# A change to a kernel

A Trainium2 kernel in raw Bass. Each change is traced through the code before it is run; then its result is given, and at the end why.

## The inputs

From the reference program:

~~~python
D_MODEL = 1024
BATCH = 1
SEQ = 512
DEPTH = 2
GRID_W = 64
CTX_LEN = 256
N_EVEN = (DEPTH + 1) // 2
N_ODD = DEPTH // 2
EPS = 1e-6
ROPE_THETA = 10000.0
CONV_K = 5
Q_BLOCK = 128
DN_HEADS = 8
DN_DK = 128
DN_DV = 128
DN_CHUNK = 64
SSD_HEADS = 16
SSD_HEAD_DIM = 64
SSD_GROUPS = 2
SSD_STATE = 128
SSD_CHUNK = 128
SSD_INNER = SSD_HEADS * SSD_HEAD_DIM
DA_HEADS = 8
DA_DIM = 64
MLA_HEADS = 8
MLA_Q_RANK = 512
MLA_KV_RANK = 256
MLA_NOPE = 128
MLA_ROPE = 64
MLA_V = 128
FFN_HIDDEN = ((8 * D_MODEL + 3 * 256 - 1) // (3 * 256)) * 256
DN_QK = DN_HEADS * DN_DK
DN_VW = DN_HEADS * DN_DV
SSD_BC = SSD_GROUPS * SSD_STATE
EV_CONV = 2 * DN_QK + DN_VW + SSD_INNER + 2 * SSD_BC
EV_GATE = DN_VW + SSD_INNER
EV_SMALL = 4 * DN_HEADS + 2 * SSD_HEADS
EV_IN = EV_CONV + EV_GATE + EV_SMALL
EV_CONV_SPLITS = [DN_QK, 2 * DN_QK, 2 * DN_QK + DN_VW, 2 * DN_QK + DN_VW + SSD_INNER, 2 * DN_QK + DN_VW + SSD_INNER + SSD_BC]
EV_MIX = DN_VW + SSD_INNER
DA_QK = DA_HEADS * 2 * DA_DIM
~~~

The reference program's inputs, by name, type and shape:

~~~text
x: float32 [1, 512, 1024]
c: float32 [1, 1024]
ctx: float32 [1, 256, 1024]
c_ctx: float32 [1024]
ada_w: float32 [2, 1024, 6144]
ada_b: float32 [2, 6144]
norm_mix: float32 [2, 1024]
norm_ffn: float32 [2, 1024]
ffn_w_in: float32 [2, 1024, 5632]
ffn_w_out: float32 [2, 2816, 1024]
ev_w_in: float32 [1, 1024, 6720]
ev_conv_w: float32 [1, 5, 4608]
ev_conv_b: float32 [1, 4608]
dn_a_log: float32 [1, 2, 8]
dn_dt_bias: float32 [1, 2, 8]
dn_norm: float32 [1, 128]
ssd_a_log: float32 [1, 2, 16]
ssd_dt_bias: float32 [1, 2, 16]
ssd_d: float32 [1, 16]
ssd_norm: float32 [1, 1024]
ev_w_out: float32 [1, 2048, 1024]
od_w_in: float32 [1, 1024, 3904]
da_q_norm: float32 [1, 64]
da_k_norm: float32 [1, 64]
da_lambda: float32 [1, 4, 64]
da_sub_norm: float32 [1, 128]
mla_q_a_norm: float32 [1, 512]
mla_w_uq: float32 [1, 512, 1536]
mla_kv_a_norm: float32 [1, 256]
mla_w_ukv: float32 [1, 256, 2048]
mla_q_norm: float32 [1, 192]
mla_k_norm: float32 [1, 192]
od_w_out: float32 [1, 2048, 1024]
~~~

## The kernel

This version passes the check below. Parts that the changes do not touch are left out, as marked.

~~~python
import math
from contextlib import ExitStack
import numpy as np
import concourse.bass as bass
from concourse import mybir
P = 128
D = 1024
KD = D // P
LAT = 512
CTX = 256
T = LAT + CTX
NT = T // P
# ... lines 13 to 96 left out
    table, slab, use, chunk = {}, 0, 0, 0
# ... lines 98 to 121 left out
SQUARED0 = {r: sum(len(SQUARED[x]) for x in range(1, r)) for r in (1, 2, 3)}
ADDED = {r: [(k, parts) for k, parts in SQUARED[r] if 0 < k < KD - 1] for r in (1, 2, 3)}
ADDED0 = {r: sum(len(ADDED[x]) for x in range(1, r)) for r in (1, 2, 3)}
SPLIT0 = {r: sum(KD - WHOLE[x] for x in range(1, r)) for r in (1, 2, 3)}
NORM_OF = {1: (0, 3, V_NFFN), 2: (1, 0, V_NMIX + 8), 3: (1, 3, V_NFFN + 8)}
SHARED = {"dn_oq": ("graw_in", 16), "out_done": ("x_in0", 16), "kr_in": ("x_in2", 16), "un_hi": ("rstd_ln", 1), "un_lo": ("rstd_done", 1), "uh0": ("sd_in0", 48), "uh1": ("sd_in1", 48), "dn_z": ("gate_exp", 4), "dn_w": ("edges", 6),
# ... lines 128 to 137 left out
          "at_x": ("un_rot", 21), "at_m": ("un_add", 21), "at_s": ("un_ss", 37), "at_r": ("un_rec", 37),
# ... lines 139 to 175 left out
def slabs(a):
    S = schedule()
    out = np.zeros((sum(n for name, (_, n, _, _) in S.items()), P, 2048), np.float32)
# ... lines 179 to 190 left out
    for layer in range(2):
        fi, fo = by_row(a["ffn_w_in"][layer]).reshape(P, KD, 2, HIDDEN), by_row(a["ffn_w_out"][layer])
        for g, n in enumerate(GROUPS):
            c0 = sum(GROUPS[:g])
# ... lines 195 to 211 left out
def ada_blocks(w):
# ... lines 213 to 217 left out
    rows = np.asarray(w).transpose(0, 2, 1).reshape(48, 2, P, D).transpose(0, 2, 1, 3)
    out = out.reshape(48, P, 2048)
    out[ADA_FIRST:] = rows[ADA_FIRST:].reshape(48 - ADA_FIRST, P, 2048)
    return out
def build(nc, a, out, scr):
# ... lines 223 to 228 left out
    def sig(name):
        name = SHARED[name][0] if name in SHARED else name
        if name not in table:
            table[name] = whole.enter_context(nc.semaphore(name))
        return table[name]
# ... lines 234 to 237 left out
    with whole:
# ... lines 239 to 256 left out
        ps = whole.enter_context(nc.psum_tensor("ps", [P, 8, 512], f32))
# ... lines 258 to 307 left out
            nsq = [tile(st, f"nsq{j}", [T]) for j in range(2)]
            nrs = tile(st, "nrs", [T])
            nmd = [tile(st, f"nmd{j}", [LAT]) for j in range(4)]
            nsl = tile(st, "nsl", [T])
        with ExitStack() as st:
            H1h, H1l = tile(st, "H1h", [KD, LAT], f32r), tile(st, "H1l", [KD, LAT], f32r)
        with ExitStack() as st:
            att = tile(st, "att", [16, LAT])
            Ah, Al = tile(st, "Ah", [16, LAT], f32r), tile(st, "Al", [16, LAT], f32r)
            asq = [tile(st, f"asq{j}", [LAT]) for j in range(2)]
            ars = [tile(st, f"ars{j}", [LAT]) for j in range(2)]
        gemm.close()
        with ExitStack() as st:
            TTs = tile(st, "TTs", [NT, 2, 4, P])
            vtok, ktok = tile(st, "vtok", [NT, 512]), tile(st, "ktok", [NT, 512])
            ATs = tile(st, "ATs", [NT, 2, 4, P])
            dv = tile(st, "dv", [4, T])
            Sall = tile(st, "Sall", [2, 4, P])
            Sst = [Sall[:, d, :, :] for d in range(2)]
            with ExitStack() as s2:
                rr = [tile(s2, f"rr{d}", [4, P]) for d in range(2)]
                vn = [tile(s2, f"vn{d}", [4, P]) for d in range(2)]
                vs = [tile(s2, f"vs{d}", [4, P]) for d in range(2)]
                to = [tile(s2, f"to{d}", [4, P]) for d in range(2)]
            KE = tile(st, "KE", [NT, 4, P])
            KEsys = tile(st, "KEsys", [BS, BS])
            bpad, bsys = tile(st, "bpad", [2, BS]), tile(st, "bsys", [2, BS])
            bsc = tile(st, "bsc", [2, BS])
            ksm, krc, kcol, qcol = (tile(st, n, [BS]) for n in ("ksm", "krc", "kcol", "qcol"))
            osum, orst = tile(st, "osum", [NT, 4]), tile(st, "orst", [NT, 4])
            dq, dk = (tile(st, f"d{n}", [4, T]) for n in "qk")
            dgg = {j: tile(st, f"dgg{j}", [2, NT, 4]) for j in (0, 2, 3, 4)}
            with ExitStack() as s3:
                rhs = [tile(s3, f"rhs{j}", [4, P]) for j in range(8)]
            with ExitStack() as s3:
                Vall = tile(s3, "Vall", [2, BS, BS])
                Wall, WT0c = tile(s3, "Wall", [BS, BS]), tile(s3, "WT0c", [BS, BS])
            with ExitStack() as s3:
                X5 = [tile(s3, f"X5{j}", [4, BS]) for j in range(NT)]
                X6 = [tile(s3, f"X6{j}", [4, 64]) for j in range(2)]
            with ExitStack() as s3:
                zbuf = tile(s3, "zbuf", [4, T])
                xjunk = tile(s3, "xjunk", [2, 4, P])
            KEc = Sall[:, :, :, :].rearrange("p d h n -> p (d h n)").rearrange("p (i s) -> p i s", s=BS)
            Bs = [banks(2 * d, 2, BS * BS).rearrange("p (i n) -> p i n", i=BS) for d in range(2)]
            Wc, WTc = (Wall[:, :, :], KEc), (WT0c[:, :, :], KEsys[:, :, :])
            dsq = TTs[:, 0:3, :, :, :].rearrange("p c d h n -> p (c d h n)").rearrange("p (h t) -> p h t", h=4)
            dout = ktok[:, :, :].rearrange("p c n -> p (c n)").rearrange("p (h t) -> p h t", h=4)
            oacc = dv[:, :, :].rearrange("p h t -> p (h t)").rearrange("p (c h n) -> p c h n", c=NT, h=4)
            R6 = dv[:, :, :].rearrange("p h t -> p (h t)")[:, 0:24 * 64].rearrange("p (s n) -> p s n", n=64)
        def place(name, kb, shape, dt=f32):
            with ExitStack() as st:
                if kb:
                    tile(st, f"{name}_at", [256 * kb])
                return tile(st, name, shape, dt)
        xtok, Btok = place("xtok", 48, [2, NT, 512]), place("Btok", 8, [2, NT, P])
        GM = [place(f"GM{j}", 80 + 4 * j, [8, P]) for j in range(3)]
        sz, szl = ([place(f"{n}{g}", 104 + 12 * g, [4, T], dt) for g in range(2)] for n, dt in (("sz", f32), ("szl", f32r)))
        srhs = [place(f"srhs{j}", 16 * (j // 4) + 2 * (j % 4), [4, P]) for j in range(8)]
        hst = [[place(f"hst{g}{d}", 36 + 4 * g + 2 * d, [512]) for d in range(2)] for g in range(2)]
        sxs = [[place(f"sxs{g}{d}", 24 + 4 * g + 2 * d, [512]) for d in range(2)] for g in range(2)]
        ssq = [place(f"ssq{j}", 140 + 2 * j, [4, P]) for j in range(2)]
        srsb = place("srs", 144, [2, P])
        srs = [srsb[:, j, :] for j in range(2)]
        ecs = [place(f"ecs{j}", 44 + 2 * j, [512]) for j in range(2)]
        cbd = place("cbd", 14, [P + NT * 32])
        cbf, dte = cbd[:, 0:P], cbd[:, P:P + NT * 32].rearrange("p (t n) -> p t n", t=NT)
        grows, heads_of = place("grows", 32, [T], f32r), place("heads_of", 72, [32 * 64], f32r)
        MhL, MhC = place("MhL", 32, [16, LAT], f32r), place("MhC", 80, [16, CTX], f32r)
        MlL, MlC = place("MlL", 64, [8, LAT], f32r), place("MlC", 96, [8, CTX], f32r)
        sx = [xT[:, 4 * g:4 * g + 4, :] for g in range(2)]
# ... lines 379 to 385 stand in the diff
        prb = [place(f"prb{j}", 120 + 6 * j, [2, T]) for j in range(3)]
        pT = [place(f"pT{j}", 109 + 2 * j, [4, P]) for j in range(4)]
        stats = place("stat", 146, [24])
        stat = [stats[:, 8 * j:8 * j + 8] for j in range(3)]
        def phase_begin(eng, k):
            for e in ("pe", "act", "dve", "pool"):
                eng.wait_ge(sig(f"{e}_phase"), k)
        def phase_end(eng, name, n=1):
            eng.drain().then_inc(sig(f"{name}_phase"), n)
        def loop(eng, n, body, first=0):
            if n - 1 > first:
                with eng.Fori(first, n - 1) as i:
                    body(i, False)
            body(n - 1, True)
        class Link:
            def __init__(self, eng, name, start=0):
                self.eng, self.sem, self.n = eng, sig(name), start
            def __call__(self, ins):
                self.n = self.n + 1
                ins.then_inc(self.sem, 1)
                self.eng.wait_ge(self.sem, self.n)
        def wide(t, k=KD, w=256):
            return t[:, 0:k * w].rearrange("p (k n) -> p k n", k=k)
        def load_slab(sp, n, i):
            w = width(n, i)
            sp.wait_ge(sig("slab_lo"), 2 * i + n + 1)
            for x in range(2):
                h = slice(x * w // 2, (x + 1) * w // 2)
                src = a["slabs"][n + 2 * i, :, h] if type(i) is int else \
                    a["slabs"][ds(2 * i + n, 1), :, h].rearrange("a p n -> p (a n)")
                sp.dma_start(raw[n % 2][:, h], src).then_inc(sig(f"slab_in{n % 2}"), 16)
        def width(n, i):
            n = n + 2 * i if type(i) is int else n
            if n == S["lat1"][0] + 3 or S["uq1"][0] <= n < S["ukv1"][0]:
                return 1024
            if S["ukv1"][0] <= n < S["out1"][0]:
                return 512
            return 256 * GROUPS[2] if any(S[f"fo{l}2"][0] <= n < S[f"fo{l}2"][0] + 4 for l in (0, 1)) else 2048
        def hi_slab(act, n, i, before=None):
            w = width(n, i)
            act.wait_ge(sig(f"slab_in{n % 2}"), 32 * i + 32 * (n // 2 + 1))
            if before is not None:
                act.wait_ge(sig("gemm_done"), before)
            nc.scalar.activation(Wh[n % 2][:, 0:w], raw[n % 2][:, 0:w], ACT.Copy).then_inc(sig("slab_hi"), 1)
        def lo_slab(pool, n, i):
            w = width(n, i)
            pool.wait_ge(sig("slab_hi"), 2 * i + n + 1)
            nc.gpsimd.tensor_tensor(Wl[n % 2][:, 0:w], raw[n % 2][:, 0:w], Wh[n % 2][:, 0:w].bitcast(f32),
                                    ALU.subtract).then_inc(sig("slab_lo"), 1)
        scr_p = scr["chunks"].rearrange("m p t -> p m t")
        vscr = scr["values"]
        mix_p = scr["mix"].rearrange("m p t -> p m t")
        def product(pe, pair, use, lhs, rhs, k, w, m=P, order=None, ready=None, cols=None, done="gemm_done", span=None):
            if use is not None:
                pe.wait_ge(sig(f"gemm_evac{pair}"), use + 1)
            for s, c in enumerate(order or range(k)):
                if span and not span[0] <= s < span[1]:
                    continue
                if ready:
                    ready(s)
                for b, at, t0, t1 in cols or ((0, 0, 0, min(w, 512)), (1, 0, 512, w)):
                    if t1 <= t0:
                        continue
                    o = ps[0:m, 2 * pair + b, at:at + t1 - t0]
                    nc.tensor.matmul(o, lhs(c)[0], rhs(c, t0, t1)[0], start=(s == 0), stop=False)
                    nc.tensor.matmul(o, lhs(c)[0], rhs(c, t0, t1)[1], start=False, stop=False)
                    last = nc.tensor.matmul(o, lhs(c)[1], rhs(c, t0, t1)[0], start=False, stop=(s == k - 1))
            return last.then_inc(sig(done), 1) if done else last
        def normed_low(eng, r, x, k):
            eng.wait_ge(sig("nq_ld"), 16 * (r - 1) + 8 * x + k + 1)
        def slab_ready(pe, n, i):
            pe.wait_ge(sig("slab_lo"), 2 * i + n + 3)
        def pe_wide(pe, name, k, hh, hl, w, ready=None, r=None):
# ... lines 459 to 537 left out
        def pe_fo_split(pe):
            n0, ns, u0, c0 = S["fo02"]
            first, n = sum(GROUPS[:2]), GROUPS[2]
# ... lines 541 to 584 left out
        def pe_ada_rows(pe, j, b, arrived):
            pe.wait_ge(sig(f"ada_in{j}"), arrived)
            pe.wait_ge(sig("ada_taken"), b + 1)
            for half in range(2):
                for x in range(4):
                    k = 4 * half + x
                    ins = nc.tensor.matmul(ps[32 * x:32 * x + 32, 4 + j, 0:256], csil[:, k, :], wide(ada[j])[:, k, :],
                                           start=(half == 0), stop=(half == 1), tile_position=(0, 32 * x))
# ... lines 593 to 668 left out
        def block32(x):
            return slice(BS * x, BS * x + BS)
        def pe_deltanet(pe, g):
            for q, c in enumerate(INTRA):
                tc = slice(c * P, (c + 1) * P)
# ... lines 674 to 689 left out
            for q, c in enumerate(INTRA):
                tc = slice(c * P, (c + 1) * P)
# ... lines 692 to 730 left out
            def far(q, c):
# ... lines 732 to 734 left out
                for h in range(4):
                    for d in range(2):
                        near, away = slice(64 * d, 64 * d + 64), slice(64 - 64 * d, 128 - 64 * d)
# ... lines 738 to 740 left out
            def corner(q, c):
# ... lines 742 to 745 left out
                for h in range(4):
                    for d in range(2):
                        near, away = slice(64 * d, 64 * d + 64), slice(64 - 64 * d, 128 - 64 * d)
# ... lines 749 to 776 left out
            for k in range(NT):
                cs = [ORDER[d][k] for d in range(2)]
                if k:
                    for bank, src, name in ((0, dk, "rec_ks"), (2, dq, "rec_qs")):
                        for d in range(2):
                            tc = slice(cs[d] * P, (cs[d] + 1) * P)
                            pe.wait_ge(sig("rec_s"), 10 * g + 2 * (k - 1) + d + 1)
                            if k > 1 and bank == 2:
                                pe.wait_ge(sig("rec_t"), 10 * g + 2 * (k - 2) + d + 1)
                            for h in range(4):
                                ins = nc.tensor.matmul(ps[:, bank + d, h * P:(h + 1) * P], src[:, h, tc], Sst[d][:, h, :],
# ... lines 788 to 847 left out
        def pe_ssd(pe):
            def turned(n):
                g, c = SITEMS[n]
                tc = slice(c * P, (c + 1) * P)
# ... lines 852 to 855 left out
                done = sum(len(x) for slot, x in SFIN.items() if slot + 1 < n - 2)
# ... lines 857 to 877 left out
            def within(n):
# ... lines 879 to 883 left out
                for h in range(8):
                    half = slice(64 * (h % 2), 64 * (h % 2) + 64)
                    ins = nc.tensor.matmul(ps[half, 4, (h // 2) * P:(h // 2 + 1) * P], xtok[:, g, c, h * 64:(h + 1) * 64],
                                           GM[n % 3][:, h, :], start=True, stop=True, tile_position=(0, 64 * (h % 2)))
                ins.then_inc(sig("sd_y"), 1)
            def read(slot, d):
# ... lines 890 to 893 left out
                tc = slice(c * P, (c + 1) * P)
                n = READS.index((g, k, d))
                pe.wait_ge(sig("ss_s"), past("ss_s") + UPDATES.index((g, k - 1, d)) + 1)
                if n:
                    name, count = read_free(slot, d)
                    pe.wait_ge(sig(name), count)
# ... lines 900 to 902 left out
            def spread(slot, d):
# ... lines 904 to 907 left out
                tc = slice(c * P, (c + 1) * P)
# ... lines 909 to 974 left out
        for first, n, w, span, gain, r in ((0, 8, LAT, 64, V_DAQ, 0), (8, 8, T, 64, V_DAK, 1), (36, 1, T, 64, V_MKR, 3),
                                           (16, 8, LAT, P, V_MQN, None), (24, 4, LAT, 64, V_MQR, 2), (28, 8, T, P, V_MKN, None)):
            for m in range(n):
                UNITS.append((first + m, w, span, gain, r, sum(x[4] is not None for x in UNITS)))
        QKV = []
        for name in ("qk1", "lat1", "dv1", "uq1", "ukv1"):
            for i in range(S[name][1]):
                for cc in range(1 if (name, i) == ("lat1", 3) else 2):
                    up = name == "ukv1"
                    m = i // 2 * 2 + cc if up else 2 * i + cc
                    kind = "rows" if name == "dv1" or up and i % 2 else "latent" if name == "lat1" and m < 6 else "unit"
                    QKV.append((name, S[name][0] + i, cc, kind, m if kind != "unit" else sum(x[3] == "unit" for x in QKV),
                                S[name][2] + i, S[name][3] + 2 * i + cc))
        SQUARES = [x for x in QKV if x[3] != "rows"]
        STORED = [x for x in QKV if x[3] != "latent"]
        ROOTS = [x for x in QKV if x[3] == "unit" or x[3] == "latent" and x[4] in (3, 5)]
        def chunk_width(x):
            return UNITS[x[4]][1] if x[3] == "unit" else T if x[3] == "rows" or x[4] >= 4 else LAT
        def latent(t, k):
            at = LAT * min(k, 4) + T * max(k - 4, 0)
            return t[:, at:at + (LAT if k < 4 else T)]
        def summed_by(eng, z):
            x = SQUARES[z]
            eng.wait_ge(sig("un_ss" if x[3] == "unit" else "la_ss"), x[4] + 1)
        def rooted_by(eng, z):
            x = ROOTS[z]
            eng.wait_ge(sig("un_root" if x[3] == "unit" else "la_root"), x[4] + 1 if x[3] == "unit" else x[4] // 2)
        def pe_chunk(pe, x):
            name, n, cc, kind, m, use, chunk = x
            k, cols = {"uq1": 4, "ukv1": 2}.get(name, KD), P if (kind, m) == ("unit", 16) else 256
            lw, ll = wide(Wh[n % 2], k, cols), wide(Wl[n % 2], k, cols)
            def tokens(c, t0, t1):
                if k == KD:
                    return Hh[:, c, t0:t1], Hl[:, c, t0:t1]
                c = c if k == 4 else c + 4
                return latent(Lh, c)[:, t0:t1], latent(Ll, c)[:, t0:t1]
            if cc == 0:
                slab_ready(pe, n, 0)
            def arrived(s):
                normed_low(pe, 2, 0, s)
                if s == 4:
                    pe_part_sum(pe, 2, 1)
            if (kind, m) == ("unit", 8):
                normed_low(pe, 2, 1, KD - 1)
            if kind != "rows":
                product(pe, cc, use, lambda c: (lw[:, c, cc * P:(cc + 1) * P], ll[:, c, cc * P:(cc + 1) * P]), tokens, k, chunk_width(x),
                        ready=arrived if chunk == S["qk1"][3] else None)
                return
            pe.wait_ge(sig(f"gemm_evac{cc}"), use + 1)
            for r in range(3):
                t = (3 * cc + r) * P
                o = ps[:, 2 * cc + r // 2, (r % 2) * 256:(r % 2) * 256 + 256]
                for c in range(k):
                    h, l = tokens(c, t, t + P)
                    nc.tensor.matmul(o, h, lw[:, c, :], start=(c == 0), stop=False)
                    nc.tensor.matmul(o, h, ll[:, c, :], start=False, stop=False)
                    ins = nc.tensor.matmul(o, l, lw[:, c, :], start=False, stop=(c == k - 1))
            ins.then_inc(sig("gemm_done"), 1)
        def pe_sums(pe, x):
            name, n, cc, kind, m, use, chunk = x
            if kind == "rows":
                return
            w, e, z = chunk_width(x), STORED.index(x) if kind == "unit" else 0, SQUARES.index(x)
            span = UNITS[m][2] if kind == "unit" else P
            pe.wait_ge(sig(f"gemm_evac{cc}"), use + 2)
            first, last = (True, True) if kind == "unit" else (m in (0, 4), m in (3, 5))
            if first:
                z = sum(ROOTS.index(y) < len(ROOTS) and QKV.index(y) < QKV.index(x) for y in ROOTS)
                if z:
                    rooted_by(pe, z - 1)
            z = SQUARES.index(x)
            for b, (t0, t1) in enumerate(((0, 512), (512, w))):
                if t1 > t0:
                    ins = nc.tensor.matmul(ps[:, 6 + b, 0:t1 - t0], ones if span == P else blk, usq[z % 2][:, t0:t1], start=first, stop=last)
            ins.then_inc(sig("un_ss" if kind == "unit" else "la_ss"), 1)
        def pe_qkv1(pe):
            pe.wait_ge(sig("ada_taken"), ADA_ROWED + 64)
            for q, x in enumerate(QKV):
                name, n, cc = x[0:3]
                if name == "uq1" and x[4] == 17:
                    pe.wait_ge(sig("la_lo"), 6)
                    pe.wait_ge(sig("la_hi"), 6)
                pe_chunk(pe, x)
# ... lines 1058 to 1063 stand in the diff
                ITEMS.append((kind, hh, x))
        def groups_of(n):
            if ITEMS[n % 12][0] == "da":
                return [[(0, kt) for kt in range(3 * j, 3 * j + 3)] for j in range(2)]
            return [[(b, kt) for kt in (2 * j, 2 * j + 1) for b in range(2)] for j in range(3)]
        def group_first(n):
            return 28 * (n // 12) + sum(len(groups_of(m)) for m in range(n % 12))
        def pe_attention(pe):
# ... lines 1072 to 1092 stand in the diff
                ins.then_inc(sig("at_s"), 1)
            def turned(i, n, j):
                g = group_first(n) + j
                if j == 0:
                    pe.wait_ge(sig("at_p"), past("at_p") + 12 * i + n + 1)
                pe.wait_ge(sig("at_pt"), past("at_pt") + 28 * i + g + 1)
                for s_, (b, kt) in enumerate(groups_of(n)[j]):
                    ins = nc.tensor.transpose(ps[:, 6, s_ * P:(s_ + 1) * P], prb[n % 3][:, b, kt * P:(kt + 1) * P], ident)
                ins.then_inc(sig("at_tr"), 1)
            def output(i, n, j):
                g, groups = group_first(n) + j, groups_of(n)
                kind, hh, x = ITEMS[n % 12]
                if j == 0:
                    pe.wait_ge(sig("at_o"), past("at_o") + 12 * i + n + 1)
                pe.wait_ge(sig("at_pt"), past("at_pt") + 28 * i + g + 2)
                v_, w = (av, P) if kind == "da" else (mv, 2 * P)
                if j == 0 and x == 0:
                    pe.wait_ge(sig(f"at_in{hh}{int(kind == 'ml')}"), 16 * (i + n // 12 + 1))
                for y in range(3 if kind == "da" else 2):
                    kt = groups[j][y][1] if kind == "da" else groups[j][2 * y][1]
                    ins = nc.tensor.matmul(ps[:, 7, 0:w], v_[hh][:, kt * P:(kt + 1) * P],
                                           pT[g % 4][:, y * w // P:(y + 1) * w // P, :], start=(kt == 0), stop=(kt == NT - 1))
                if j == len(groups) - 1:
                    ins.then_inc(sig("at_pv"), 1)
            def turn(i, first, last):
                for n in range(12):
                    if not (last and n == 11):
                        scores(i, n + 1)
                    if first and n == 0:
                        continue
                    m = n - 1 if n else 11
                    k = i if n else i - 1
                    for j in range(len(groups_of(m))):
                        turned(k, m, j)
                        if j:
                            output(k, m, j - 1)
                        elif not (first and n == 1):
                            before = (m - 1) % 12
                            output(k if m else k - 1, before, len(groups_of(before)) - 1)
            for cc in range(2):
                pe.wait_ge(sig(f"gemm_evac{cc}"), S["out1"][2] + 1)
            pe.wait_ge(sig("un_sin"), 21)
            scores(0, 0)
            turn(0, True, False)
            with pe.Fori(1, 3) as i:
                turn(i, False, False)
            turn(3, False, True)
            for j in range(3):
                turned(3, 11, j)
                if j:
                    output(3, 11, j - 1)
                else:
                    output(3, 10, len(groups_of(10)) - 1)
            output(3, 11, 2)
        def pe_ffn(pe, layer, w):
            hh, hl = (H1h, H1l) if layer else (Hh, Hl)
            for grp, n in enumerate(GROUPS):
                pe_wide(pe, f"fi{layer}{grp}", KD, hh, hl, w, r=None if grp else 2 * layer + 1)
                first = 22 * layer + sum(GROUPS[:grp])
                if (layer, grp) == (0, 2):
                    pe_fo_split(pe)
                else:
                    pe_wide(pe, f"fo{layer}{grp}", n, Gh, Gl, w, ready=lambda s: pe.wait_ge(sig("hid_lo"), first + s + 1))
        def att_arrived(pe, s):
            for k in {0: (0,), 1: (1,), 2: (2,), 4: (3,), 6: (4,), 8: (5,), 10: (6,), 12: (7,)}.get(s, ()):
                pe.wait_ge(sig("an_sq"), past("an_sq") + k + 1)
                if k >= 2:
                    pe.wait_ge(sig("an_root"), past("an_root") + k - 1)
                nc.tensor.matmul(ps[:, 4 + k % 2, :], ones, asq[k % 2][:, :], start=True, stop=True).then_inc(sig("an_ss"), 1)
            pe.wait_ge(sig("an_lo"), past("an_lo") + s + 1)
        def tensor_program(pe):
# ... lines 1164 to 1202 left out
        def act_high(act, r, w, layer, part, k):
            act.wait_ge(sig("mod_done"), 8 * r + k + 1)
            c = 48 * layer + 8 * part + k
# ... lines 1206 to 1230 left out
        def act_part_high(act, r, x, k):
            layer, part, _ = NORM_OF[r]
            hh, (t0, t1) = H1h if r == 3 else Hh, HALVES[r][x]
            act.wait_ge(sig("nq_md"), 16 * (r - 1) + 8 * x + k + 1)
            src, bias = nmd[k % 4][:, 0:t1 - t0], mod[:, int(t0 >= LAT), 48 * layer + 8 * part + k:48 * layer + 8 * part + k + 1]
# ... lines 1236 to 1355 left out
        def act_deltanet(act, g):
# ... lines 1357 to 1414 left out
            def corner_taken(q, c):
                act.wait_ge(sig("dn_y6"), 6 * g + q + 1)
                for d in range(2):
                    near, away = slice(64 * d, 64 * d + 64), slice(64 - 64 * d, 128 - 64 * d)
# ... lines 1419 to 1606 left out
        def act_late(act, name, i, jj):
            if name not in LATE:
                return
            u, per, half, _ = late_chunk(name, i, jj)
            act.wait_ge(sig("late_c"), past("late_c") + 2)
            for c in range(per):
                j = c if per == 2 else jj
                act.wait_ge(sig("ada_taken"), late_taken(name, u + c - 1))
                act.dma_start(adl[:, j, :].unsqueeze(1), a["ada"].rearrange("b p n -> p b n")[:, ds(ADA_IN0 + half, 1), j * D:(j + 1) * D])\
# ... lines 1616 to 1641 left out
        def act_attention(act):
            def exps(i, n):
                kind, hh, x = ITEMS[n % 12]
# ... lines 1645 to 1647 left out
                for x in range(2):
                    ins = nc.scalar.activation(prb[n % 3][:, x, :], banks(b0, 3, 2 * T)[:, x * T:(x + 1) * T], ACT.Exp,
                                               bias=st[:, x:x + 1], scale=(64 if kind == "da" else 192) ** -0.5,
# ... lines 1651 to 1657 left out
            def taken(i, n):
                kind, hh, x = ITEMS[n % 12]
                act.wait_ge(sig("at_pv"), past("at_pv") + 12 * i + n + 4)
                w, c = (P, x * P) if kind == "da" else (2 * P, 2 * x * P)
                nc.scalar.activation(att[:, ds(2 * i + (hh if kind == "da" else 8 + hh), 1), c:c + w], ps[:, 7:8, 0:w], ACT.Copy)\
# ... lines 1663 to 1748 left out
        def rows_stored(e):
            return sum(x[3] == "rows" for x in STORED[e % 4:e + 1:4])
# ... lines 1751 to 1753 left out
        def act_qkv1(act):
            def taken(x):
# ... lines 1756 to 1760 left out
                else:
# ... lines 1762 to 1764 left out
                    if kind == "rows":
# ... lines 1766 to 2032 left out
        def dve_low(dve, r, w, layer, part, k):
            dve.wait_ge(sig("hi_done"), 8 * r + k + 1)
            c = 48 * layer + 8 * part + k
# ... lines 2036 to 2040 left out
        def dve_gains(dve, r):
            layer, part, gain = NORM_OF[r]
            c, n = 48 * layer + 8 * part, 1 if r == 3 else 2
# ... lines 2044 to 2046 left out
        def dve_part_steps(dve, r, x):
            layer, part, _ = NORM_OF[r]
            hh, hl = (H1h, H1l) if r == 3 else (Hh, Hl)
            (t0, t1), c = HALVES[r][x], 48 * layer + 8 * part
# ... lines 2051 to 2077 left out
        def dve_ada(dve, u, half, j, x):
            if x == 0:
                dve.wait_ge(sig(f"ada_in{j}"), 8 * ADA_FIRST + 16 * half + 16)
# ... lines 2081 to 2088 left out
        def dve_late(dve, name, i, jj):
            if name not in LATE:
                return
            u, per, half, call = late_chunk(name, i, jj)
# ... lines 2093 to 2095 left out
            for c in range(per):
                j = c if per == 2 else jj
                dve.wait_ge(sig(f"ada_in{j}"), 8 * ADA_FIRST + 16 * (ADA_IN0 - ADA_FIRST) + 16 * half + 16)
# ... lines 2099 to 2104 left out
            at = slice(0, 2) if per == 2 else slice(jj, jj + 1)
# ... lines 2106 to 2184 left out
        def dve_deltanet(dve, g):
# ... lines 2186 to 2217 left out
            for j in range(BS - 1):
                n = BS - 1 - j
                spans = ((slice(j + 1, BS), slice(j, j + 1), slice(0, j + 1)), (slice(0, n), slice(n, n + 1), slice(n, BS)))
                held = [ps[:, 5, 256 * d:256 * d + n * (j + 1)].rearrange("p (i n) -> p i n", n=j + 1) for d in range(2)]
                for d, (rows, pivot, cols) in enumerate(spans):
                    if j:
                        dve.wait_ge(sig("dn_sv"), sv + 4 * j + 7 + d)
                    nc.vector.tensor_tensor(held[d], Bs[d][:, rows, pivot].broadcast_to([P, n, j + 1]),
                                            V[d][:, pivot, cols].broadcast_to([P, n, j + 1]), ALU.mult).then_inc(sig("dn_sv"), 1)
                for d, (rows, pivot, cols) in enumerate(spans):
                    dve.wait_ge(sig("dn_sv"), sv + 4 * j + 9 + d)
                    nc.vector.tensor_tensor(V[d][:, rows, cols], V[d][:, rows, cols], held[d], ALU.subtract).then_inc(sig("dn_sv"), 1)
# ... lines 2230 to 2252 left out
            def bank(b):
                return ps[:, b, :].rearrange("p (h n) -> p h n", h=4)
            def gated(f):
                c = FINAL[f][0]
                dve.wait_ge(sig("dn_ot"), 6 * g + f + 1)
                nc.vector.scalar_tensor_tensor(dout[:, :, c * P:(c + 1) * P], bank(6 + f % 2), vec[:, V_DNN:V_DNN + 1],
# ... lines 2259 to 2261 left out
            for k in range(NT):
                cs = [ORDER[d][k] for d in range(2)]
                for d in range(2):
                    c = cs[d]
                    if k:
                        dve.wait_ge(sig("rec_ks"), 10 * g + 2 * (k - 1) + d + 1)
                        nc.vector.tensor_tensor(bank(d), bank(d), bc(2, d, c), ALU.mult).then_inc(sig("rec_m"), 1)
                        dve.wait_ge(sig("rec_m"), 10 * g + 2 * (k - 1) + d + 1)
                        nc.vector.tensor_tensor(rr[d][:, :, :], vtok[:, c, :].rearrange("p (h n) -> p h n", h=4), bank(d),
                                                ALU.subtract).then_inc(sig("rec_r"), 1)
                for d in range(2):
                    if k < NT - 1:
                        dve.wait_ge(sig("rec_su"), 10 * g + 2 * k + d + 1)
                        if k:
                            dve.wait_ge(sig("rec_sd"), 8 * g + 2 * (k - 1) + d + 1)
                            nc.vector.tensor_tensor(Sst[d], Sst[d], bank(6 + d), ALU.add).then_inc(sig("rec_s"), 1)
                        else:
                            nc.vector.tensor_copy(Sst[d], bank(6 + d)).then_inc(sig("rec_s"), 1)
# ... lines 2280 to 2283 left out
                for d in range(2):
                    c = cs[d]
                    dve.wait_ge(sig("rec_ob"), 12 * g + 2 * k + d + 1)
                    if k:
                        dve.wait_ge(sig("rec_t"), 10 * g + 2 * (k - 1) + d + 1)
                        if c in seen:
                            nc.vector.tensor_tensor(bank(4 + d), bank(4 + d), to[d][:, :, :], ALU.add).then_inc(sig("rec_acc"), 1)
                            dve.wait_ge(sig("rec_acc"), 6 * g + len(seen_twice) + 1)
                            seen_twice.add(c)
                            nc.vector.tensor_tensor(oacc[:, c, :, :], oacc[:, c, :, :], bank(4 + d), ALU.add).then_inc(sig("rec_o"), 1)
                        else:
                            nc.vector.tensor_tensor(oacc[:, c, :, :], to[d][:, :, :], bank(4 + d), ALU.add).then_inc(sig("rec_o"), 1)
                    else:
                        nc.vector.tensor_copy(oacc[:, c, :, :], bank(4 + d)).then_inc(sig("rec_o"), 1)
# ... lines 2298 to 2318 left out
        def dve_ssd(dve):
# ... lines 2320 to 2339 left out
            def joined(g, c, bank, name, n):
                y = ps[:, bank, :].rearrange("p (h n) -> p h n", h=4)
# ... lines 2342 to 2379 left out
            def finished(x):
                n, (g, c) = FINS.index(x), x
                tc = slice(c * P, (c + 1) * P)
# ... lines 2383 to 2390 left out
            def mixed_low(c):
# ... lines 2392 to 2394 left out
                else:
                    g = c // 4 - 2
                    dve.wait_ge(sig("ss_out"), past("ss_out") + max(n + 1 for n, x in enumerate(FINS) if x[0] == g))
                    lat, ctx, ll, lc = (t[g][:, c % 4, w] for t in (sz, szl) for w in (slice(0, LAT), slice(LAT, T)))
# ... lines 2399 to 2440 left out
        def residual(dve, use, pair, layer, part, k, w):
            dve.wait_ge(sig("gemm_done"), use)
            c = 48 * layer + 8 * part
# ... lines 2444 to 2448 left out
        def residual_half(dve, r, x, k, pair, layer, part, done):
            t0, t1 = HALVES[r][x]
            c = 48 * layer + 8 * part + k
# ... lines 2452 to 2503 left out
        def dve_ffn(dve, layer, w):
            for grp, n in enumerate(GROUPS):
                first = 22 * layer + sum(GROUPS[:grp])
# ... lines 2507 to 2616 left out
        def dve_attention(dve):
            def maxima(i, n):
                kind, hh, x = ITEMS[n % 12]
                st, b0 = stat[n % 3], 3 * (n % 2)
                dve.wait_ge(sig("at_s"), past("at_s") + 12 * i + n + 1)
# ... lines 2622 to 2624 left out
                nc.vector.tensor_scalar(st[:, 0:2], st[:, 0:2], -(64 if kind == "da" else 192) ** -0.5, None, ALU.mult)\
                    .then_inc(sig("at_m"), 1)
            def weights(i, n):
                kind, hh, x = ITEMS[n % 12]
# ... lines 2629 to 2633 left out
                if kind == "da":
# ... lines 2635 to 2639 left out
                done = sum(ITEMS[m % 12][0] == "da" for m in range(n % 12)) + 8 * (n // 12) + 1
# ... lines 2641 to 2712 left out
        def sp_stage(sp, name, start=0):
# ... lines 2714 to 2734 left out
        def sync_program(sp):
# ... lines 2736 to 2767 left out
            for g in range(2):
# ... lines 2769 to 2778 left out
                for t, m in ((sB[g], 32 + g), (sC[g], 34 + g)):
                    sp.dma_start(t, scr["chunks"][m]).then_inc(sig(f"sd_in{g}"), 16)
# ... lines 2781 to 2805 left out
            for n in range(n0, S["out1"][0] + 1):
                early = "rows" if n >= S["ukv1"][0] + 6 else None
                for x in STORED:
                    if (x[1], x[3]) == (n - 1, early):
                        store_chunk(sp, x)
                if n < S["out1"][0]:
                    load_slab(sp, n + 2, 0)
                for x in STORED:
                    if x[1] == n - 1 and x[3] != early:
                        store_chunk(sp, x)
                if n == S["uq1"][0] + 1:
                    sp.wait_ge(sig("gemm_done"), S["uq1"][3])
                    stored(sp, unit_store(8))
                    heads_da_keys(sp, 0, 0)
                if n == S["uq1"][0] + 2:
                    stored(sp, unit_store(0))
                    heads_da_queries(sp, 0, 0)
                if n == S["ukv1"][0] + 1:
                    sp.wait_ge(sig("gemm_done"), S["ukv1"][3])
                    for e in (unit_store(16), unit_store(25)):
                        stored(sp, e)
                    rope_keys(sp)
                if n == S["ukv1"][0] + 2:
                    stored(sp, unit_store(17))
                    heads_ml_rope(sp, 0, 0)
                    heads_ml_queries(sp, 0, 0)
                if n == S["ukv1"][0] + 3:
                    stored(sp, unit_store(29))
                    heads_ml_keys(sp, 0, 0)
                    for x in STORED:
                        if x[1] == S["dv1"][0]:
                            stored(sp, STORED.index(x))
                    head_values(sp, 0, 0, 0)
                if n == S["ukv1"][0] + 4:
                    for x in STORED:
                        if x[1] == S["ukv1"][0] + 1:
                            stored(sp, STORED.index(x))
                    head_values(sp, 0, 0, 1)
            phase_begin(sp, 12)
            for j in range(4):
                sp.wait_ge(sig(f"ustore{j}"), 16 * sum(x[3] == "rows" for x in STORED[j::4]))
            for j in range(2):
                sp.wait_ge(sig(f"uh{j}"), past(f"uh{j}") + 32 * len(range(j, len(UNITS), 2)))
            heads_da_keys(sp, 0, 1)
            heads_da_queries(sp, 0, 1)
            heads_ml_rope(sp, 0, 1)
            heads_ml_queries(sp, 0, 1)
            heads_ml_keys(sp, 0, 1)
            for x in range(2):
                head_values(sp, 0, 1, x)
            for i in range(1, 4):
                for hh in range(2):
                    sp.wait_ge(sig("at_s"), past("at_s") + 12 * i + 6 * hh - 7)
                    heads_da_keys(sp, i, hh)
                    heads_da_queries(sp, i, hh)
                    sp.wait_ge(sig("at_s"), past("at_s") + 12 * i + 6 * hh - 6)
                    heads_ml_rope(sp, i, hh)
                    heads_ml_queries(sp, i, hh)
                    heads_ml_keys(sp, i, hh)
                    sp.wait_ge(sig("at_pv"), past("at_pv") + 12 * i + 6 * hh - 3)
                    for x in range(2):
                        head_values(sp, i, hh, x)
            sp_stage(sp, "out1", 1)
            sp_ffn(sp, 1)
            u0 = S[f"fo1{len(GROUPS) - 1}"][2]
            for k in range(KD):
                sp.wait_ge(sig(f"gemm_evac{k % 2}"), u0 + k // 2 + 2)
                sp.dma_start(out[k], xT[:, k, 0:LAT]).then_inc(sig("out_done"), 16)
            sp.wait_ge(sig("out_done"), past("out_done") + 16 * KD)
        def unit_store(m):
            return [STORED.index(x) for x in STORED if x[3:5] == ("unit", m)][0]
        def stored(sp, e):
            m = STORED[e][4]
            if STORED[e][3] == "unit":
                sp.wait_ge(sig(f"uh{m % 2}"), past(f"uh{m % 2}") + 32 * (m // 2 + 1))
# ... lines 2881 to 2894 stand in the diff
                    sp.dma_start((krh, krl)[part][64 * half:64 * half + 64, :].bitcast(f32), scr[name][36, 0:64, :]).then_inc(sig("kr_in"), 16)
        def heads_ml_rope(sp, i, hh):
            for half, name in enumerate(("chunks", "lows")):
                sp.dma_start(mrs[hh][64 * half:64 * half + 64, :].bitcast(f32), scr[name][24 + i, 64 * hh:64 * hh + 64, 0:LAT])\
                    .then_inc(sig(f"ml_in{hh}"), 16)
        def heads_ml_queries(sp, i, hh):
            for part, name in enumerate(("chunks", "lows")):
                sp.dma_start((mqh, mql)[part][hh][:, :].bitcast(f32), scr[name][2 * i + hh + 16, :, 0:LAT]).then_inc(sig(f"ml_in{hh}"), 16)
        def heads_ml_keys(sp, i, hh):
            for part, name in enumerate(("chunks", "lows")):
                sp.dma_start((mkh, mkl)[part][hh][:, :].bitcast(f32), scr[name][2 * i + hh + 28, :, :]).then_inc(sig(f"ml_in{hh}"), 16)
        def head_values(sp, i, hh, x):
            sp.dma_start((av, mv)[x][hh][:, :].rearrange("p (t n) -> p t n", n=P),
                         vscr[x].rearrange("(t p) n -> p t n", p=P)[:, :, ds(256 * i + P * hh, P)]).then_inc(sig(f"at_in{hh}{x}"), 16)
        def store_chunk(sp, x):
            name, n, cc, kind, m, use, chunk = x
            e = STORED.index(x)
            if kind == "rows":
                sp.wait_ge(sig(f"gemm_evac{cc}"), use + 2)
                src = ebuf[e % 4][:, :].rearrange("p (t n) -> p t n", t=3)
                dst = vscr[int(name == "ukv1")].rearrange("(t p) n -> p t n", p=P)[:, 3 * cc:3 * cc + 3, 256 * (m // 2):256 * (m // 2) + 256]
            else:
                first, w = UNITS[m][0:2]
                for name, t, dst in (("un_hi", uh, "chunks"), ("un_lo", ul, "lows")):
                    sp.wait_ge(sig(name), past(name) + m + 1)
                    sp.dma_start(scr[dst][first, :, 0:w], t[m % 2][:, 0:w].bitcast(f32)).then_inc(sig(f"uh{m % 2}"), 16)
                return
            sp.dma_start(dst, src).then_inc(sig(f"ustore{e % 4}"), 16)
        block = whole.enter_context(nc.Block())
        @block.sync
        def _(sp):
            sync_program(sp)
        @block.scalar
        def _(act):
            scalar_program(act)
        @block.gpsimd
        def _(pool):
            gpsimd_program(pool)
        @block.vector
        def _(dve):
            vector_program(dve)
        @block.tensor
        def _(pe):
            tensor_program(pe)
def kernel(**inputs):
    import concourse.bacc as bacc
    from concourse.bass_utils import run_bass_kernel_spmd
    f32 = mybir.dt.float32
    host = {name: np.asarray(v) for name, v in inputs.items()}
    nc = bacc.Bacc("TRN2", target_bir_lowering=False, num_devices=1)
    weights, gate_w = slabs(host)
    tokens = np.concatenate([host["x"][0], host["ctx"][0]], axis=0)
    packed = {"slabs": weights, "gate_w": gate_w, "ada": ada_blocks(host["ada_w"]), "small": small_vectors(host),
              "xT": np.ascontiguousarray(tokens.T).reshape(KD, P, T), "consts": constants(),
              "cond": np.broadcast_to(np.stack([host["c"][0], host["c_ctx"]]), (P, 2, D))}
    arrays, a = {}, {}
    for name, arr in packed.items():
        arrays["in_" + name] = np.ascontiguousarray(arr, np.float32)
        a[name] = nc.dram_tensor("in_" + name, arr.shape, f32, kind="ExternalInput").ap()
    out = nc.dram_tensor("out", (KD, P, LAT), f32, kind="ExternalOutput").ap()
    kw = {}
    scr = {"chunks": nc.dram_tensor("chunks", (52, P, T), f32, **kw).ap(),
           "values": nc.dram_tensor("values", (2, T, D), f32, **kw).ap(),
           "lows": nc.dram_tensor("lows", (37, P, T), f32, **kw).ap(),
           "mix": nc.dram_tensor("mix", (16, P, T), f32, **kw).ap()}
    build(nc, a, out, scr)
    r = run_bass_kernel_spmd(nc, [arrays], core_ids=[0])
    return np.ascontiguousarray(r.results[0]["out"].reshape(D, LAT).T).reshape(1, LAT, D)
~~~

## The check

Each version is built for the chip and then run in the instruction-level simulator with its race detector on. The run must end, and the outputs must be finite and agree with the reference within bounds. A version can fail by a data race, a semaphore race, a deadlock, NaN or inf, wrong values, a read of memory that it has not written, or a refusal by the build. The simulator fills memory that was never written with NaN and refuses most reads of bytes that still belong to an earlier tile.

## Change 1, to the kernel above

~~~diff
--- before.py
+++ after.py
@@ -379,7 +379,7 @@
         sflat = raws[:, :, :].rearrange("p a n -> p (a n)")
         sB, sC = ([sflat[:, 2048 * x + g * T:2048 * x + (g + 1) * T] for g in range(2)] for x in range(2))
         das, dak, mkh, mkl, mqh, mql, mrs = ([place(f"{n}{j}", at + (b0, b1)[j], shape, f32r) for j in range(2)] for n, at, b0, b1, shape in (
-            ("das", 0, 64, 81, [2, 2, LAT]), ("dak", 8, 64, 81, [2, T]), ("mkh", 0, 2, 95, [T]), ("mkl", 3, 2, 95, [T]),
+            ("das", 0, 64, 81, [2, LAT]), ("dak", 8, 64, 81, [2, T]), ("mkh", 0, 2, 95, [T]), ("mkl", 3, 2, 95, [T]),
             ("mqh", 0, 10, 101, [LAT]), ("mql", 2, 10, 101, [LAT]), ("mrs", 4, 10, 101, [LAT])))
         krh, krl = place("krh", 26, [T], f32r), place("krl", 29, [T], f32r)
         av, mv = [place("av0", 18, [T]), place("av1", 138, [T])], [place("mv0", 21, [T]), place("mv1", 78, [T])]
@@ -1058,6 +1058,7 @@
                 if q:
                     pe_sums(pe, QKV[q - 1])
             pe_sums(pe, QKV[-1])
+        BESIDE = ((0, 0), (1, 0), (0, 1), (1, 1), (0, 2), (3, 0), (1, 2), (3, 1), (2, 0), (2, 1), (3, 2), (2, 2))
         ITEMS = []
         for hh in range(2):
             for kind, x in (("da", 0), ("da", 1), ("ml", 0), ("da", 2), ("da", 3), ("ml", 1)):
@@ -1072,21 +1073,27 @@
             def scores(i, n):
                 kind, hh, x = ITEMS[n % 12]
                 if x == 0:
-                    name, count = (f"da_in{hh}", 96) if kind == "da" else (f"ml_in{hh}", 96)
+                    name, count = (f"da_in{hh}", 64) if kind == "da" else (f"ml_in{hh}", 96)
                     pe.wait_ge(sig(name), past(name) + count * (i + n // 12) + count)
                     if kind == "ml":
                         pe.wait_ge(sig("kr_in"), past("kr_in") + 64)
                 pe.wait_ge(sig("at_e"), past("at_e") + 12 * i + n + 1)
                 b0 = 3 * (n % 2)
                 four = ((1, 0, 256, b0 + 1, 256), (0, 0, 512, b0, 0), (0, 512, T, b0 + 1, 0), (1, 256, T, b0 + 2, 0))
+                if kind == "da":
+                    tq = slice(x * P, (x + 1) * P)
+                    for z, y in BESIDE:
+                        b, t0, t1, bank, c = four[z]
+                        rows, q, k = slice(64 * b, 64 * b + 64), int(y == 2), int(y == 1)
+                        ins = nc.tensor.matmul(ps[:, bank, c:c + t1 - t0], das[hh][rows, q, tq], dak[hh][rows, k, t0:t1],
+                                               start=(y == 0 and z != 2), stop=(y == 2), skip_group_check=True)
+                    ins.then_inc(sig("at_s"), 1)
+                    return
                 for b, t0, t1, bank, c in four:
-                    tq = slice(x * P, (x + 1) * P) if kind == "da" else slice((2 * x + b) * P, (2 * x + b + 1) * P)
-                    if kind == "da":
-                        terms = ((das[hh][:, 0, b, tq], dak[hh][:, b, t0:t1]), (das[hh][:, 1, b, tq], dak[hh][:, b, t0:t1]))
-                    else:
-                        qh, ql, qr, kh, kl = (t[hh] for t in (mqh, mql, mrs, mkh, mkl))
-                        terms = ((qh[:, tq], kh[:, t0:t1]), (qh[:, tq], kl[:, t0:t1]), (ql[:, tq], kh[:, t0:t1]),
-                                 (qr[:, tq], krh[:, t0:t1]), (qr[:, tq], krl[:, t0:t1]))
+                    tq = slice((2 * x + b) * P, (2 * x + b + 1) * P)
+                    qh, ql, qr, kh, kl = (t[hh] for t in (mqh, mql, mrs, mkh, mkl))
+                    terms = ((qh[:, tq], kh[:, t0:t1]), (qh[:, tq], kl[:, t0:t1]), (ql[:, tq], kh[:, t0:t1]),
+                             (qr[:, tq], krh[:, t0:t1]), (qr[:, tq], krl[:, t0:t1]))
                     for y, (q, k) in enumerate(terms):
                         ins = nc.tensor.matmul(ps[:, bank, c:c + t1 - t0], q, k, start=(y == 0 and (b, t0) != (0, 512)),
                                                stop=(y == len(terms) - 1), skip_group_check=True)
@@ -2881,14 +2888,11 @@
             else:
                 sp.wait_ge(sig(f"ustore{e % 4}"), 16 * rows_stored(e))
         def heads_da_keys(sp, i, hh):
-            for half, name in enumerate(("chunks", "lows")):
-                sp.dma_start(dak[hh][64 * half:64 * half + 64, :, :].bitcast(f32),
-                             scr[name][2 * i + hh + 8, :, :].rearrange("(b p) t -> p b t", b=2)).then_inc(sig(f"da_in{hh}"), 16)
+            for part, name in enumerate(("chunks", "lows")):
+                sp.dma_start(dak[hh][:, part, :].bitcast(f32), scr[name][2 * i + hh + 8, :, :]).then_inc(sig(f"da_in{hh}"), 16)
         def heads_da_queries(sp, i, hh):
             for part, name in enumerate(("chunks", "lows")):
-                for half in range(2):
-                    sp.dma_start(das[hh][64 * half:64 * half + 64, part, :, :].bitcast(f32),
-                                 scr[name][2 * i + hh, :, 0:LAT].rearrange("(b p) t -> p b t", b=2)).then_inc(sig(f"da_in{hh}"), 16)
+                sp.dma_start(das[hh][:, part, :].bitcast(f32), scr[name][2 * i + hh, :, 0:LAT]).then_inc(sig(f"da_in{hh}"), 16)
         def rope_keys(sp):
             for part, name in enumerate(("chunks", "lows")):
                 for half in range(2):
~~~

### Trace

1. The hunks.
- Hunk 1: `das` shrinks from `[2, 2, LAT]` to `[2, LAT]` f32r, at 64 and 81 KiB. `dak` keeps `[2, T]` at 72 and 89 KiB.
- Hunk 2: a new table `BESIDE` of 12 pairs (z, y).
- Hunk 3: the `da_in{hh}` count goes from 96 to 64. The "da" branch of `scores` now issues 12 matmuls with 64-partition operands at partition 0 or 64, into banks `b0`, `b0+1`, `b0+2`, then increments `at_s`. The "ml" branch is only dedented.
- Hunk 4: `heads_da_keys` and `heads_da_queries` each issue two 128-partition DMAs into `dak[hh][:, part, :]` and `das[hh][:, part, :]`, on `da_in{hh}`.

2. Space. `das` is now 2 × 512 × 4 = 4096 B, inside its former 8192 B. `dak` starts at the fixed `at = 8`, so it stays at 72 to 78 and 89 to 95 KiB, with `mkh1` from 95. Every access has become smaller or stayed the same.

3. The count on `da_in`. Before: keys 2 DMAs and queries 2 × 2 DMAs, 6 × 16 = 96, which agrees with the old constant. After: 2 + 2 DMAs, 4 × 16 = 64. The wait is `past(name) + 64 * (i + n // 12) + 64`.
- `scores(0, 0)`: `da_in0 >= past + 64`, all four loads.
- `scores(0, 6)`: `da_in1 >= past + 64`.
- `scores(0, 12)`: `da_in0 >= past + 128`, the loads of i = 1.
- `scores(3, 6)`: `da_in1 >= past + 256`; `sync_program` loads head 1 four times, 256.

Can the next group's increments fill an earlier wait? For i = 1, hh = 0 the loads wait on `at_s >= past + 5`. `scores(0, 0)` makes the first increment, so five increments mean items 0 to 4 are done, and those hold all four "da" items of hh = 0. For hh = 1 the wait is `past + 11`, through item 10, the last "da" item of hh = 1. The same wait covers the overwrite of `das` and `dak`. Whether `da_in` appears in `SHARED` or is waited on elsewhere lies in lines left out.

4. DMA shapes and sources. `dak[hh][:, part, :]` is [128, 768] from `scr[name][2*i+hh+8, :, :]`, [128, 768]. `das[hh][:, part, :]` is [128, 512] from `[.., :, 0:LAT]`. Units 0 to 7 are stored at width LAT and units 8 to 15 at width T by `store_chunk`, into both "chunks" and "lows". The top index is 2·3+1+8 = 15, below 37. Both parts and all 128 partitions are written before the wait of step 3 is met. The `.bitcast(f32)` on the destination makes both sides f32, so the SP queue casts nothing.

5. The arithmetic. Partitions 64b to 64b+63 hold map b, axis 1 holds hi (0) or lo (1). y = 0 gives qh·kh, y = 1 (`k = 1`) gives qh·kl, y = 2 (`q = 1`) gives ql·kh. The old form contracted over [hi; lo] keys and also held ql·kl, which the "ml" terms drop as well. `BESIDE` holds every z in 0..3 with every y in 0..2 once, in ascending y per z. Operands are lhsT [64, 128] and rhs [64, 256 or 512] on the same start partition, output [128, ≤ 512] within one bank. The output layout is the same `four`.

6. Row tiles and banks, with b0 = 0 (b0 = 3 shifts every bank by 3).
- z0: b = 1, bank 1, columns 256:512, rows 64:128.
- z1: b = 0, bank 0, columns 0:512, rows 0:64.
- z2: b = 0, bank 1, columns 0:256, rows 0:64.
- z3: b = 1, bank 2, columns 0:512, rows 64:128.

The Trainium skill, "TensorE: Matmul & The Clock Gate", states that the row tile follows the start partition of `lhsT` and `rhs`, and that matmuls of different row tiles run concurrently, although they start and end in program order. So z0 and z3 run on the upper row tile, z1 and z2 on the lower one. The sequence as (tile, bank):
1 (upper, 1), 2 (lower, 0), 3 (upper, 1), 4 (lower, 0), 5 (upper, 1), 6 (upper, 2), 7 (lower, 0), 8 (upper, 2), 9 (lower, 1), 10 (lower, 1), 11 (upper, 2), 12 (lower, 1).

7. Written-bits. `start=(y == 0 and z != 2)` sets first_mm on matmul 1 (bank 1), 2 (bank 0) and 6 (bank 2). Each clears only its own bank, over all four quadrants because M = 128. Matmul 9 (z2, y0) has no first_mm and finds columns 0:256 of bank 1 cleared by matmul 1 and not written since, so it overwrites; 10 and 12 add. No second first_mm hits a bank within the item. In program order the sums are right.

8. Is bank 1 written by two row tiles with nothing between them? Yes: matmuls 1, 3, 5 write it from rows 64:128, and matmuls 9, 10, 12 write it from rows 0:64, all over 128 output partitions, so every quadrant is shared. The loop has no `wait_ge`, and the only `then_inc` is on matmul 12. The Trainium skill, "PSUM — Partial Sum Buffer", states that different row tiles may not access one bank at the same time, that software has to synchronise them, that disjoint columns of one bank × quadrant still collide, and that such a pair of TensorE writes was measured to raise the collision error.

9. Does the spacing in `BESIDE` close it? Matmuls 6 and 8 queue on the upper tile behind 5, and 7 precedes 9 on the lower tile. By streamed columns the upper tile finishes 5 after 768 and the lower tile reaches 9 after 1536. That is a margin of timing. In-order start and in-order end do not say that 5 has ended when 9 starts; no semaphore or drain says it either. In the old code z0 and z2 used the full 128 rows, where queue order was enough. `skip_group_check=True` names an accumulation-group check; nothing printed makes it an ordering. The suspicion stays open and leads to a bank conflict between matmul 5 and matmul 9.

10. Neighbours across items. The next `scores` uses the other three banks and waits on `at_e`; `turned` and `output` use banks 6 and 7 with full rows. The `at_s` increment sits on the last matmul, and matmuls end in program order, so `maxima` reads finished scores. The branch increments `at_s` once per item, as before, and the removed block carried no waits.

11. Weighing. Space, counts, sources, operand shapes and accumulation flags close. One place does not: bank `b0+1` is written from both row tiles without synchronisation, first in `scores(0, 0)`, and in every "da" item after it. The gap of three matmuls makes an actual overlap unlikely on the chip, but the check asks what orders the accesses, and only the queue does. The forecast is a PSUM bank conflict between matmuls 5 and 9, reported as a data race.

Verdict before the run: it fails with a data race (chance of passing: 38 in 100).

### Result

The version failed with a data race.

~~~text
PsumBankConflict: PSUM bank conflict (core 0): PE WRITE(ps) and the earlier PE WRITE(ps) both use PSUM bank 1, partitions 0-31, and nothing orders them: the earlier instruction is PE instruction #10309 and engine PE is only synchronized with PE instructions through #10304. PSUM collision: two Tensor Engine matmuls from different row tiles (stationary operands at SBUF partitions 64 and 0, tiling mode 64x128) write the same PSUM bank quadrant (partitions 0-127 and 0-127) without ordering. The PE array runs different row tiles of one tiling mode concurrently; on trn2 this is NRT error 1004 (PSUM_COLLISION) at 4 or more fp32 columns per matmul and silently wrong sums at 1-2 columns.
Prior Instruction I-19635 :  PE Matmult out=[dt.float32@ps_set+768:[[4096, 128], [1, 256]]] in=[dt.float32r@dak0_set+98304:[[1536, 64], [1, 256]], dt.float32r@das0_set+66048:[[1024, 64], [1, 128]]] start_tensor_calc=False stop_tensor_calc=True tile_size=(64, 128) tile_position=(64, 0) 
Current Instruction I-19639 :  PE Matmult out=[dt.float32@ps_set+512:[[4096, 128], [1, 256]]] in=[dt.float32r@dak0_set+512:[[1536, 64], [1, 256]], dt.float32r@das0_set:[[1024, 64], [1, 128]]] start_tensor_calc=False stop_tensor_calc=False tile_size=(64, 128) tile_position=(0, 0) 
~~~

## Trying a fix

Steps 8 and 9 found this. I-19635 is matmul 5, `(0, 2)` on rows 64; I-19639 is matmul 9, `(2, 0)` on rows 0; both write bank 1. One repair is to complete matmul 5 first; a drain between them leaves shared counts untouched.

~~~diff
--- before.py
+++ after.py
@@ -1085,4 +1085,6 @@
                     for z, y in BESIDE:
                         b, t0, t1, bank, c = four[z]
+                        if (z, y) == (2, 0):
+                            pe.drain()
                         rows, q, k = slice(64 * b, 64 * b + 64), int(y == 2), int(y == 1)
                         ins = nc.tensor.matmul(ps[:, bank, c:c + t1 - t0], das[hh][rows, q, tq], dak[hh][rows, k, t0:t1],
~~~

The drain empties the array after matmul 8, so matmuls 1, 3 and 5 have landed before 9, 10 and 12 enter bank `b0+1`. Banks `b0` and `b0+2` keep one row tile each, and `at_e` guards the next item. Space, counts and written-bits stay as traced. The open risk is whether the race detector takes a drain without an increment and wait as ordering on its own engine. Chance of passing: 69 in 100.

The patched version passed the check.

The run confirms that `pe.drain()` before pair (2, 0) satisfies the race detector, which settles the forecast's open risk there; the patched version was not run on a chip. The patch cures the fault but adds more order than needed: matmuls 6 and 8 must also end before 9 starts, so their overlap with 9 and 10 is given up. An increment on matmul 5 with a wait before 9 would order only what is needed.

## Why change 1 failed

The Trainium skill, "PSUM — Partial Sum Buffer", gives the rule: different row tiles may not access one bank at once, and software must synchronise them. Before the change both groups used 128-row operands, one tile, where program order sufficed. On a chip an overlap gives error 1004 by the same page; whether the three matmuls between the pair prevent an overlap in practice is not run.

The trace in hindsight. Steps 8 and 9 decided it. One clause of step 5 is false: the "ml" terms drop ql·kl only between `mqh`, `mql` and `mkh`, `mkl`. `mrs` holds hi and lo queries in its two halves and `krl` holds lo keys in both, so the term of `qr` with `krl` keeps that product; this does not touch the verdict. Step 3 left open whether `da_in` is shared or awaited in left-out lines; the patched version keeps the count 64, which closes that doubt in the simulator. The same pass supports step 5 (ql·kl dropped) and step 7 (the `start` flags), both unchanged there. The column counts of step 9, 768 and 1536, recount correctly, but the margin on a chip is not run.

To carry over. When a change splits full-height matmuls into row tiles, of 64 or of 32 rows, list tile and PSUM bank for each matmul in issue order. Wherever two row tiles of one tiling mode write one bank quadrant, even in disjoint columns, look for a completion increment on the earlier tile's last matmul into that bank quadrant or on a later matmul, and a wait for it, or for what follows from it, before the later tile's first one into it, or for a drain between the two.
